# A change to a kernel

A Trainium2 kernel in raw Bass. Each change is traced through the code before it is run; then its result is given, and at the end why.

## The inputs

From the reference program:

~~~python
D_MODEL = 1024
BATCH = 1
SEQ = 256
DEPTH = 1
N_META = 16
BLOCK_Q = 128
EPS = 1e-6
MLA_HEADS = 8
MLA_Q_RANK = 256
MLA_KV_RANK = 256
MLA_NOPE_DIM = 64
MLA_ROPE_DIM = 32
MLA_V_DIM = 64
MLA_QK_DIM = MLA_NOPE_DIM + MLA_ROPE_DIM
ROPE_THETA = 10000.0
DIFF_HEADS = 4
DIFF_HEAD_DIM = 64
DIFF_V_DIM = 2 * DIFF_HEAD_DIM
DIFF_QK_WIDTH = DIFF_HEADS * 2 * DIFF_HEAD_DIM
DIFF_V_WIDTH = DIFF_HEADS * DIFF_V_DIM
NUM_BUCKETS = 32
MAX_DISTANCE = 128
_S1 = MLA_Q_RANK
_S2 = _S1 + MLA_KV_RANK
_S3 = _S2 + MLA_ROPE_DIM
_S4 = _S3 + DIFF_QK_WIDTH
_S5 = _S4 + DIFF_QK_WIDTH
IN_WIDTH = _S5 + DIFF_V_WIDTH
IN_SPLITS = (_S1, _S2, _S3, _S4, _S5)
MIX_WIDTH = MLA_HEADS * MLA_V_DIM + DIFF_V_WIDTH
PEER_HEADS = 8
PEER_N_KEYS = 128
PEER_N_EXPERTS = PEER_N_KEYS * PEER_N_KEYS
PEER_TOPK = 16
PEER_QUERY_DIM = 256
PEER_SUBKEY_DIM = PEER_QUERY_DIM // 2
PEER_CHUNK = 128
N_ATTN_HEADS = 8
HEAD_DIM = 64
ATTN_WIDTH = N_ATTN_HEADS * HEAD_DIM
N_CONV_GROUPS = 8
CONV_GROUP_DIM = 64
def setup_inputs(seed=0):
    out = dict(first_inputs(seed))
    for name, value in second_inputs(seed + 1).items():
        if name != "x":
            out[name + "_2"] = value
    return out
def setup_inputs(seed=0):
    import zlib
    import numpy as np
    out = dict(_drawn_inputs(seed))
    spreads = {}
    factors = {'mla_q_norm': 6.59,
     'mla_kv_norm': 6.169,
     'mla_qk_norm_q': 6.63,
     'mla_qk_norm_k': 6.446,
     'diff_q_norm': 2.882,
     'diff_k_norm': 3.148,
     'diff_subln': 7.587,
     'b_ada_2': 2.935,
     'norm1_g_2': 8.0,
     'norm2_g_2': 8.0,
     'b_merge_2': 22.513,
     'norm3_g_2': 64.0,
     'final_g_2': 7.941,
     'ffn_norm': 3.338,
     'w_attn_out_2': 3.8}
    for name, (base, spread) in spreads.items():
        noise = np.random.default_rng([zlib.crc32(name.encode()), seed]).standard_normal(out[name].shape)
        drawn = base * np.exp(spread * noise) if base else spread * noise
        out[name] = __import__('jax').numpy.asarray(drawn.astype(out[name].dtype))
    for name, factor in factors.items():
        out[name] = (out[name] * factor).astype(out[name].dtype)
    return out
~~~

## The kernel

This version passes the check below. Parts that the changes do not touch are left out, as marked.

~~~python
import math
from contextlib import ExitStack
import numpy as np
import concourse.bass as bass
from concourse import mybir
F32 = mybir.dt.float32
F32R = mybir.dt.float32r
U32 = mybir.dt.uint32
ACT = mybir.ActivationFunctionType
ALU = mybir.AluOpType
AX = mybir.AxisListType.X
P = 128
D = 1024
KD = D // P
SEQ, META = 256, 16
KEYS = META + SEQ
ROWS = (P, P, META)
COL0 = (META, META + P, 0)
QT = 2
EPS = 1e-6
NEG = -1e30
MH, MQR, MKVR, NOPE, ROPE, MV = 8, 256, 256, 64, 32, 64
QK = NOPE + ROPE
HALF = ROPE // 2
DH, DD = 4, 64
DV = 2 * DD
LAMBDA_INIT = 0.8 - 0.6 * math.exp(0.0)
BUCKETS, MAX_DIST = 32, 128
C_C, C_ROPE = 0, MQR + MKVR
C_DQ = C_ROPE + ROPE
C_DK = C_DQ + DH * 2 * DD
C_DV = C_DK + DH * 2 * DD
IN_W = C_DV + DH * DV
PH, NK, TOPK, PQ = 8, 128, 16, 256
SLOTS = PH * TOPK
FF = 2816
FT = FF // P
SH, SD = 8, 64
CW = 512
ADA_W = 256
class Signal:
    def __init__(self, sem):
        self.sem, self.sent = sem, 0
    def mark(self, ins):
        self.sent += 1
        ins.then_inc(self.sem, 1)
    def step(self, eng, ins):
        self.mark(ins)
        eng.wait_ge(self.sem, self.sent)
def bucket_one_hot():
    dist = KEYS - 1 - np.arange(KEYS + SEQ)
    n = np.maximum(dist, 0)
    exact = BUCKETS // 2
    large = exact + (np.log(np.maximum(n, 1).astype(np.float32) / np.float32(exact))
                     / np.float32(math.log(MAX_DIST / exact)) * np.float32(BUCKETS - exact)).astype(np.int32)
    bucket = np.where(n < exact, n, np.minimum(large, BUCKETS - 1))
    return ((bucket[None] == np.arange(BUCKETS)[:, None]) & (dist >= 0)[None]).astype(np.float32)
def rope_table():
    inv = np.float32(10000.0) ** (-np.arange(HALF, dtype=np.float32) / np.float32(HALF))
    ang = np.arange(KEYS, dtype=np.float32)[:, None] * inv[None]
    return np.concatenate([np.cos(ang), np.sin(ang)], 1).astype(np.float32)
def spread(ap, *shape):
    while len(ap.shape) < len(shape):
        ap = ap.unsqueeze(len(ap.shape))
    return ap.to_broadcast(list(shape))
def program(nc, t, out):
    ctx = ExitStack()
    with ctx:
        def sb(name, cols, dt=F32, rows=P):
            return ctx.enter_context(nc.sbuf_tensor(name, [rows, cols], dt))
        def sem(name):
            return ctx.enter_context(nc.semaphore(name))
        def signal(name):
            return Signal(sem(name))
        RING, SLOT = 6, 2048
        hx = sb("hx", QT * D)[:].rearrange("p (t d) -> p t d", t=QT)
# ... lines 77 to 83 left out
        stats = sb("stats", 128)[:]
# ... lines 85 to 91 left out
        small = sb("small", 256)[:]
        def area(tensor, at, cols):
            assert at + cols <= tensor.shape[1]
            return tensor[:, at:at + cols]
# ... lines 96 to 127 left out
        NM = 4
# ... lines 129 to 143 left out
        def table(n, dt=F32, cols=SLOTS):
            at = B0 + 7168 + P * n if n < 15 else C0 + 512 + P * (n - 15) if n < 19 else WR + P * (n - 19)
            tab = area(arena, at, cols)
            return tab if dt == F32 else tab.bitcast(dt)
# ... lines 148 to 155 left out
        GB = 8
# ... lines 157 to 164 left out
        CHUNK = KD // 2 * ADA_W
        ada_chunk = [[(area(ring, Y0 + 1536 + QT * D + KD * SEQ + i * CHUNK, CHUNK) if s == 0 else late[:, 3 * D + i * CHUNK:3 * D + (i + 1) * CHUNK])
                      .rearrange("p (k n) -> p k n", k=KD // 2) for i in range(2)] for s in range(3)]
        uT = area(arena, 0, KD * SEQ).rearrange("p (k n) -> p k n", k=KD)
        nrm = area(arena, 2048, QT * D).rearrange("p (t d) -> p t d", t=QT)
        silu = area(arena, 4096, 2 * SEQ).rearrange("p (b n) -> p b n", b=2)
        hT = area(arena, 4608, 4 * SEQ).rearrange("p (b n) -> p b n", b=4)
        part = area(arena, 5632, D)
        g_final = area(arena, 6656, D)
        at = [7680]
        def mix(cols, *dims):
            piece = area(arena, at[0], cols)
            at[0] += cols
            return piece.rearrange("p (a n) -> p a n", a=dims[0]) if dims else piece
        PAD = SEQ + 2
# ... lines 180 to 182 left out
        ZW = SEQ + P
        zx, zlog, zsp = (mix(4 * ZW, 4) for _ in range(3))
        assert at[0] <= B0
        def rounded(name, base, col, cols):
            return nc.alloc_sbuf_tensor_at(name, [P, cols], F32R, offset=base + 4 * col)[:]
        HI_AT = (7680, 9728, 11776, 13824, 17928, 19976)
# ... lines 189 to 192 left out
        u_lo = rounded("u_lo", arena_at, 0, KD * SEQ).rearrange("p (k n) -> p k n", k=KD)
        u_hi = rounded("u_hi", arena_at, 2048, KD * SEQ).rearrange("p (k n) -> p k n", k=KD)
# ... lines 195 to 199 left out
        psum = [ctx.enter_context(nc.psum_tensor(f"bank{i}", [P, 512], F32)) for i in range(8)]
        LB = 4
# ... lines 202 to 204 left out
        fill_dram = nc.dram_tensor("bias_by_distance", [4, KEYS + SEQ], F32, kind="Internal")
        SKEW = P * (KEYS + SEQ + 1)
        skew_dram = nc.dram_tensor("bias_by_distance_skewed", [DH, SKEW], F32, kind="Internal")
# ... lines 208 to 224 left out
        sums, roots = signal("sums"), signal("roots")
        dve, act = signal("dve"), signal("act")
        gains_ready, fill_ready = signal("gains_ready"), signal("fill_ready")
        xn_ready, c_row_ready = signal("xn_ready"), signal("c_row_ready")
        m_ready, p_ready = signal("m_ready"), signal("p_ready")
        a_ready, y_ready = signal("a_ready"), signal("y_ready")
        dk_ready, dq_ready = signal("dk_ready"), signal("dq_ready")
        head_ready = signal("head_ready")
        lam_sums, lam_exps = signal("lam_sums"), signal("lam_exps")
        stored = sem("stored")
        ld_wq = [sem(f"ld_wq{i}") for i in range(4)]
        ld_keys, ld_gffn = sem("ld_keys"), sem("ld_gffn")
        hn_ready, c_ready = signal("hn_ready"), signal("c_ready")
        ld_ada, ld_ada_bias = [sem(f"ld_ada{i}") for i in range(2)], sem("ld_ada_bias")
        gps, gps_go = signal("gps"), sem("gps_go")
        ada_ready, ada_full, ada_free, mod_ready = (signal(n) for n in ("ada_ready", "ada_full", "ada_free", "mod_ready"))
        hi_ready, lo_ready = signal("hi_ready"), signal("lo_ready")
        mix_hi_ready, mix_lo_ready, conv_in = signal("mix_hi_ready"), signal("mix_lo_ready"), signal("conv_in")
        u_hi_ready, u_split, h_order = signal("u_hi_ready"), signal("u_split"), signal("h_order")
        bests, softs, routed = signal("bests"), signal("softs"), signal("routed")
        rows_ld = [sem(f"rows_ld{i}") for i in range(GB)]
        rows_free = sem("rows_free")
        expert8_ready = signal("expert8_ready")
        n_ready = signal("n_ready")
        u_even, u_odd = signal("u_even"), signal("u_odd")
        flipped = signal("flipped")
        b_sums, b_roots = signal("b_sums"), signal("b_roots")
        w_ld = [sem(f"w_ld{i}") for i in range(RING)]
        gu_full, silu_ready, h_ready, down_done = (signal(n) for n in ("gu_full", "silu_ready", "h_ready", "down_done"))
        ffn_out = signal("ffn_out")
        x_full, x_act, x_dve = signal("x_full"), signal("x_act"), signal("x_dve")
        z_full, z_free, e_ready, sp_ready, prob_ready = (signal(n) for n in ("z_full", "z_free", "e_ready", "sp_ready", "prob_ready"))
        masked = signal("masked")
        log_ready, min_ready, conv_ready, merged_ready = (signal(n) for n in ("log_ready", "min_ready", "conv_ready", "merged_ready"))
        ld_final, out_ready = sem("ld_final"), signal("out_ready")
        dots_ready, acts_ready = signal("dots_ready"), signal("acts_ready")
        STEPS = [(tt, g) for tt in range(QT) for g in range(4)]
        def maps(g):
            return range(4) if g < 2 else range(0, 4, 2)
# ... lines 264 to 273 left out
        for tt in range(3):
            a_jobs += [("q", tt, n) for n in range(2) if tt < QT] + [("kv", tt, n) for n in range(2)]
        a_jobs += [("dv", tt) for tt in range(3)] + [("dkT", tt) for tt in range(3)] + [("dqT", tt) for tt in range(QT)]
        for tt in range(3):
            a_jobs += [("qT", tt, n) for n in range(2) if tt < QT] + [("kT", tt, n) for n in range(2)]
        for i, (tt, g) in enumerate(STEPS):
            a_jobs += [("pT", i, m) for m in maps(g)]
        d_jobs += [("hnT", tt, b) for tt in range(QT) for b in range(2)]
        ADA_JOBS = ("columns", 0, 1)
        a_jobs += [("ada", job) for job in ADA_JOBS]
        a_jobs += [("keysT", n) for n in range(4)]
        QUARTERS = ((0, 1, 2, 3), (3, 2, 1, 0))
        q_jobs = []
        for tt in range(QT):
# ... lines 288 to 292 left out
        def bank_of(job, at, lane):
            return lane[at[job] % LB]
        def open_bank(pe, job, at, lane, free):
            if at[job] >= LB:
                pe.wait_ge(free.sem, at[job] - LB + 1)
            return bank_of(job, at, lane)
        def full_bank(eng, job, at, lane, full):
            eng.wait_ge(full.sem, at[job] + 1)
            return bank_of(job, at, lane)
# ... lines 302 to 310 left out
        ROWS_OF = {("x", 2): META, ("c", 2): META, ("dk", 2): META, ("k", 2): META}
        BLOCKS = FT // 2
        MIX = [("in", n) for n in range(20)] + [("conv", n) for n in range(2)] + [("attn", n) for n in range(2)] + [("out", n) for n in range(4)]
        FIRST = (0, 3 * BLOCKS + len(MIX))
        MIX0 = 3 * BLOCKS
        MIX_COLS = [256 * n for n in (*range(6, 12), *range(0, 6), *range(12, 20))]
# ... lines 317 to 322 left out
        def ffn_slot(f, parity, c):
            return (FIRST[f] + 3 * parity + c) % RING
        def landed(f, i, parity, c):
            return i * 16 + 16 * ((FIRST[f] + 3 * parity + c) // RING + 1)
        def split_count(f, b, c):
            base = f * 3 * BLOCKS
            if isinstance(b, int) and (b == 0 and c < 2 or b == BLOCKS - 1 and c == 2):
                return base + (c + 1 if c < 2 else 3 * BLOCKS)
            return b * 3 + (base + (0, 1, 5)[c])
        IN = 20
        def mix_slot(n):
            return (MIX0 + n) % RING
        def mix_hi_of(n):
            if n < 14:
                return mix_hi[("sga", "sgb")[n % 2]]
            return mix_hi[{14: "conv", 15: "sgb"}.get(n, ("conv", "qk")[n % 2])]
        def each_block(eng, tile, split):
            def both(i, parity, last=False):
                b = i * 2 + parity
                tile(b * 2, 2 * parity)
                if not last:
                    for c in range(2):
                        split(i + 1 if parity else i, 1 - parity, c)
                tile(b * 2 + 1, 2 * parity + 1)
                split(i, parity, 2)
# ... lines 348 to 355 left out
        def _(sp):
# ... lines 357 to 404 left out
            def ffn_loads(f):
                w_gu = t[f"ffn{f + 1}_w_gu_2"][0].rearrange("(k p) n -> p k n", p=P)
                w_down = t[f"ffn{f + 1}_w_down_2"][0].rearrange("(j p) n -> p j n", p=P)
                def block_loads(b, parity, waits):
                    for c in range(3):
                        slot = (FIRST[f] + 3 * parity + c) % RING
                        waits(b, parity, c)
                        dst = w_slots[slot].rearrange("p (k n) -> p k n", k=KD if c < 2 else 2)
                        src = w_gu[:, :, bass.ds(b * 256 + c * FF, 256)] if c < 2 else w_down[:, bass.ds(b * 2, 2), :]
                        sp.dma_start(dst, src).then_inc(w_ld[slot], 16)
                def first(b, parity, c):
                    n = 3 * b + c
                    if f == 0 and n < 2:
                        sp.wait_ge(d_full.sem, d_at["yT", QT - 1, 1] + 1)
                    elif f == 0 and n < 4:
                        sp.wait_ge(hn_ready.sem, QT)
                    elif f == 0:
                        sp.wait_ge(routed.sem, QT)
                    else:
                        mix_slot_used(len(MIX) - RING + n)
                def steady(b, parity, c):
                    if c < 2:
                        sp.wait_ge(gu_full.sem, b * 2 + (f * FT - 2))
                    else:
                        sp.wait_ge(down_done.sem, b * 2 + (f * FT - 2))
# ... lines 430 to 435 left out
            def mix_slot_used(n):
                kind, m = MIX[n]
                job = {"in": ("in", m), "conv": ("ya", 2 * m + 1), "attn": ("yb", 2 * m + 1), "out": ("wo", m)}[kind]
                sp.wait_ge(x_full.sem, x_at[job] + 1)
# ... lines 440 to 454 left out
            for tt in range(QT):
                sp.wait_ge(out_ready.sem, tt + 1)
                sp.dma_start(out[0, tt * P:(tt + 1) * P], nrm[:, tt]).then_inc(stored, 16)
            sp.wait_ge(stored, 16 * QT)
        @block.gpsimd
        def _(pool):
# ... lines 461 to 483 left out
            ADA_OPS = 4
            CHUNKS = D // ADA_W
            def load_ada(s, m, i, half):
                ks = slice(half * KD // 2, (half + 1) * KD // 2)
                gp.dma_start(ada_chunk[s][half], w_ada[:, ks, bass.ds(i * ADA_W + (3 * s + m) * D, ADA_W)]).then_inc(ld_ada[half], 16)
            def sum_ada(s, m, i, half):
                pool.wait_ge(ld_ada[half], i * 16 + ((3 * s + m) * CHUNKS * 16 + 16))
                c = ada_chunk[s][half]
                dst = ada_sum[s][m][:, bass.ds(i * ADA_W, ADA_W)]
                ops = [(c, c, spread(c_act[:, half * KD // 2:(half + 1) * KD // 2], P, KD // 2, ADA_W), ALU.mult)]
                ops += [(c[:, 0:w], c[:, 0:w], c[:, w:2 * w], ALU.add) for w in (2, 1)]
                ops += [(dst, dst, c[:, 0], ALU.add)]
                for n, (o, x, y_, op) in enumerate(ops):
                    if n == ADA_OPS - 1:
                        pool.sem_inc(gps_go, 1)
                    gp.tensor_tensor(o, x, y_, op).then_inc(gps.sem, 1)
                    pool.wait_ge(gps.sem, i * (2 * ADA_OPS) + (gps.sent + half * ADA_OPS + n + 1))
# ... lines 501 to 521 left out
            def final_scale(s):
                if s == 0:
                    pool.wait_ge(a_free.sem, a_at["ada", "columns"] + 1)
                else:
                    pool.wait_ge(ada_free.sem, len(ADA_JOBS) * (s - 1) + 1)
                g = GAIN[f"norm{s + 1}_g_2"]
                gps.step(pool, gp.tensor_scalar(mod[:, s, 1], mod[:, s, 1], 1.0, None, ALU.add))
                mod_ready.mark(gp.tensor_tensor(mod[:, s, 1], mod[:, s, 1], gains[:, g:g + KD], ALU.mult))
# ... lines 530 to 533 left out
            for phase, (src, tt) in enumerate((("peer_u", 0), ("peer_u", 1), ("peer_v", 0), ("peer_v", 1))):
# ... lines 535 to 537 left out
                with gp.Fori(0, SLOTS // (2 * GB)) as i:
                    for half in range(2):
                        first = (i * 2 + (phase * (SLOTS // GB) + half)) * GB
                        pool.wait_ge(rows_free, first + 1)
                        idx = expert8[:, half * GB:(half + 1) * GB]
                        gp.tensor_copy(idx, expert[tt][:, bass.ds((i * 2 + half) * GB, GB)]).then_inc(expert8_ready.sem, 1)
                        pool.wait_ge(expert8_ready.sem, i * 2 + (phase * (SLOTS // GB) + half + 1))
                        for j in range(GB):
                            pool.wait_ge(rows_free, first + (j + 1))
                            pool.wait_ge(routed.sem, tt + 1)
                            gp.indirect_dma_start(out=rows[:, j], out_offset=None, in_=weights,
# ... lines 549 to 554 left out
        def _(sc_e):
            ac = nc.scalar
            def root(name, rows=P):
                k, cols, width = norm_at[name]
                sc_e.wait_ge(sums.sem, k + 1)
                roots.mark(ac.activation(rstd[0:rows, cols], stats[0:rows, cols], ACT.Sqrt, bias=eps[0:rows], scale=1.0 / width))
            def evac(job, pairs, scale=1.0):
                bank = full_bank(sc_e, job, a_at, lane_a, a_full)
                for dst, src in pairs(bank):
                    last = ac.activation(dst, src, ACT.Copy, scale=scale)
                a_free.mark(last)
            ac.dma_start(w_slot[0], t["w_in"][0].rearrange("(k p) n -> p k n", p=P)[:, :, C_C:C_C + 512]).then_inc(ld_c, 16)
            sc_e.wait_ge(consts.sem, 9)
            for tt in range(3):
                root(("x", tt), ROWS[tt])
            sc_e.wait_ge(gains_ready.sem, 1)
            c_ready.mark(ac.activation(c_act, gains[:, GAIN["c_2"]:GAIN["c_2"] + KD], ACT.Silu))
            for tt in range(3):
# ... lines 573 to 589 left out
                    def kv(b):
                        b = b[0:ROWS[tt], :].rearrange("p (h c) -> p h c", h=4)
                        k4 = k_row[0:ROWS[tt], tt].rearrange("p (h c) -> p h c", h=MH)[:, 4 * n:4 * n + 4, 0:NOPE]
                        v4 = v_row[0:ROWS[tt], tt].rearrange("p (h c) -> p h c", h=MH)[:, 4 * n:4 * n + 4]
                        return [(k4, b[:, :, 0:NOPE]), (v4, b[:, :, NOPE:])]
# ... lines 595 to 608 left out
            for tt in range(3):
# ... lines 610 to 615 left out
                for n in range(2):
                    evac(("kT", tt, n), lambda b: [(kT[0:QK, 4 * n:4 * n + 4, COL0[tt]:COL0[tt] + r],
                                                    b[0:QK, 0:4 * r].rearrange("p (h n) -> p h n", h=4))],
                         scale=gains[0:QK, GAIN["mla_qk_norm_k"]:GAIN["mla_qk_norm_k"] + 1])
            sc_e.wait_ge(lam_sums.sem, 1)
            lam_exps.mark(ac.activation(lam[:, 2:4], lam[:, 0:2], ACT.Exp))
            for i in range(len(STEPS) + 1):
                if i < len(STEPS):
                    tt, g = STEPS[i]
                    nk = META + P * (tt + 1)
                    sc_e.wait_ge(m_ready.sem, i + 1)
                    if i >= 2:
                        sc_e.wait_ge(a_full.sem, a_at["pT", i - 2, maps(STEPS[i - 2][1])[-1]] + 1)
                    for m in range(4):
                        last = ac.activation(pb[i % 2][:, m, 0:nk], sc[i % 2][:, m, 0:nk], ACT.Exp,
# ... lines 631 to 633 left out
                if i:
                    tt, g = STEPS[i - 1]
                    if i >= 2:
                        sc_e.wait_ge(d_full.sem, d_at["o", i - 2] + 1)
                    for m in maps(g):
                        s = m
# ... lines 640 to 642 left out
            for job in ADA_JOBS:
                if job == "columns":
                    evac(("ada", job), lambda b: [(mod[:, 0, 0:2], b[:, 0:2 * KD].rearrange("p (m k) -> p m k", m=2))])
                else:
                    evac(("ada", job), lambda b: [(gates[0][:, job * 512:(job + 1) * 512], b[:, :])], scale=0.5)
            root("h1")
            for n in range(4):
                evac(("keysT", n), lambda b: [(keysT[:, 4 * n:4 * n + 4], b[:, :].rearrange("p (s n) -> p s n", s=4))])
            for job in q_jobs:
                what, tt, n = job
                dst = pqT[:, 4 * n:4 * n + 4, P * tt:P * tt + P] if what == "pq" else ps[tt][:, 4 * n:4 * n + 4]
                evac(job, lambda b: [(dst, b[:, :].rearrange("p (s n) -> p s n", s=4))])
            def soft(tt):
                sc_e.wait_ge(bests.sem, tt + 1)
                softs.mark(ac.activation(gate[tt], gate[tt], ACT.Exp))
            for tt in range(QT):
                soft(tt)
            for tt in range(QT):
                sc_e.wait_ge(dots_ready.sem, tt + 1)
                acts_ready.mark(ac.activation(dots[tt], dots[tt], ACT.Gelu))
            def round_slot(f):
                def split(i, parity, c):
                    slot = ffn_slot(f, parity, c)
                    sc_e.wait_ge(w_ld[slot], landed(f, i, parity, c))
                    ac.activation(w_hi[slot], w_slots[slot], ACT.Copy).then_inc(hi_ready.sem, 1)
                return split
            for c in range(2):
                round_slot(0)(0, 0, c)
            def norm_part(s):
                b = slice(2 * s, 2 * s + 2)
                sc_e.wait_ge(b_sums.sem, s + 1)
                b_roots.mark(ac.activation(rstd[:, b], stats[:, b], ACT.Sqrt, bias=eps, scale=1.0 / D))
                if s == 3:
                    return
                sc_e.wait_ge(mod_ready.sem, s + 1)
                for j in (1, 3):
                    sc_e.wait_ge(flipped.sem, 4 * s + j + 1)
                    for k in (2 * j, 2 * j + 1):
                        u_odd.mark(ac.activation(uT[:, k], psum[j][:, (k % 2) * SEQ:(k % 2 + 1) * SEQ], ACT.Identity,
                                                 scale=mod[:, s, 1, k:k + 1], bias=mod[:, s, 0, k:k + 1]))
                sc_e.wait_ge(u_odd.sem, u_odd.sent)
                for j in (1, 3):
                    last = ac.activation(u_hi[:, 2 * j:2 * j + 2], uT[:, 2 * j:2 * j + 2], ACT.Copy)
                u_hi_ready.mark(last)
            def silu_part(f):
                def tile(j, c):
                    sc_e.wait_ge(gu_full.sem, j + (f * FT + 1))
                    if f or not isinstance(j, int) or j >= 2:
                        sc_e.wait_ge(h_ready.sem, j + (f * FT - 1))
                    ac.activation(silu[:, c % 2], psum[c][:, 0:SEQ], ACT.Silu).then_inc(silu_ready.sem, 1)
                each_block(ac, tile, round_slot(f))
            def ada_out(s):
                for n, job in enumerate(ADA_JOBS):
                    sc_e.wait_ge(ada_full.sem, len(ADA_JOBS) * (s - 1) + n + 1)
                    if job == "columns":
                        ada_free.mark(ac.activation(mod[:, s, 0:2], psum[n][:, 0:2 * KD].rearrange("p (m k) -> p m k", m=2), ACT.Copy))
                    else:
                        ada_free.mark(ac.activation(gates[s][:, job * 512:(job + 1) * 512], psum[n][:, :], ACT.Copy, scale=(0.5, 1.0, 0.5)[s]))
            norm_part(0)
            silu_part(0)
            def round_mix(n):
                slot = mix_slot(n)
                sc_e.wait_ge(w_ld[slot], 16 * ((MIX0 + n) // RING + 1))
                if n == 14:
                    sc_e.wait_ge(conv_in.sem, 1)
                mix_hi_ready.mark(ac.activation(mix_hi_of(n), w_slots[slot], ACT.Copy))
            for n in range(2):
# ... lines 710 to 712 left out
            def x_out(n):
                sc_e.wait_ge(x_full.sem, n + 1)
                if n + 2 < IN:
                    round_mix(n + 2)
# ... lines 717 to 731 left out
            def soft_part(r):
                sc_e.wait_ge(min_ready.sem, r + 1)
                act.step(sc_e, ac.activation(zx, zx, ACT.Exp))
                e_ready.mark(ac.activation(zx, zx, ACT.Ln, bias=1.0))
            def prob_part(r):
                sc_e.wait_ge(log_ready.sem, r + 1)
                prob_ready.mark(ac.activation(zx, zlog, ACT.Exp))
            for n in range(6):
# ... lines 740 to 750 left out
            for n in range(14, IN):
                x_out(n)
            sc_e.wait_ge(x_full.sem, x_at["wo", 0] + 1)
            for c in range(2):
                round_slot(1)(0, 0, c)
# ... lines 756 to 760 left out
        def _(pe):
            te = nc.tensor
            def d_bank(job):
                return open_bank(pe, job, d_at, lane_d, d_free)
            def a_bank(job):
                return open_bank(pe, job, a_at, lane_a, a_free)
            def flip(bank, at, src, rows, cols):
                return te.transpose(bank[0:cols, at:at + rows], src, ident[0:rows, 0:rows])
# ... lines 769 to 780 left out
            def chunk(name, rhs, width, tiles):
                for tt in tiles:
                    bank = a_bank((name, tt))
                    pe.wait_ge(d_free.sem, d_at["nT", tt, 1] + 1)
                    for k in range(KD):
                        last = te.matmul(bank[0:ROWS[tt], 0:width], nT[:, k, COL0[tt]:COL0[tt] + ROWS[tt]], rhs[:, k],
                                         start=(k == 0), stop=(k == KD - 1))
                    a_full.mark(last)
# ... lines 789 to 893 left out
            def over_partitions(bank, s, job):
                if job == "columns":
                    for col in range(2 * KD):
                        m, k = divmod(col, KD)
                        last = te.matmul(bank[:, col:col + 1], ada_sum[s][m][:, k * P:(k + 1) * P], ones[:, 0:1], start=True, stop=True)
                    return last
                return te.matmul(bank[:, :], ones, ada_sum[s][2][:, job * 512:(job + 1) * 512], start=True, stop=True)
# ... lines 901 to 944 left out
                                             hnT[:, k, P * tt:P * tt + P], start=(k == 0), stop=(k == KD - 1))
                    else:
                        last = te.matmul(bank[:, j * NK:(j + 1) * NK], pqT[:, 4 * n + j, P * tt:P * tt + P], keysT[:, 4 * n + j], start=True, stop=True)
                a_full.mark(last)
            def transposed_norm(s):
                for j in range(4):
                    for tt in range(QT):
                        if j == 0:
                            pe.wait_ge(n_ready.sem, QT * s + tt + 1)
                    for a in range(2):
                        for tt in range(QT):
                            last = flip(psum[j], a * SEQ + tt * P, nrm[:, tt, (2 * j + a) * P:(2 * j + a + 1) * P], P, P)
                    flipped.mark(last)
                pe.wait_ge(u_even.sem, 4 * (s + 1))
                pe.wait_ge(u_odd.sem, 4 * (s + 1))
                pe.wait_ge(u_split.sem, s + 1)
            THREE = ((0, 0), (0, 1), (1, 0))
            def ffn(f):
                def up(j, c, i):
                    if f or not isinstance(j, int) or j >= 4:
                        pe.wait_ge(h_ready.sem, j + (f * FT - 3))
                    parity = c // 2
                    for w in range(2):
                        if c % 2 == 0:
                            pe.wait_ge(lo_ready.sem, split_count(f, i * 2 + parity, w))
                        slot = ffn_slot(f, parity, w)
                        weight = [x.rearrange("p (k n) -> p k n", k=KD) for x in (w_hi[slot], w_lo[slot])]
                        for k in range(KD):
                            for n, (a, b) in enumerate(THREE):
                                last = te.matmul(psum[c][:, w * SEQ:(w + 1) * SEQ], weight[a][:, k, (c % 2) * P:(c % 2 + 1) * P], (u_hi, u_lo)[b][:, k],
                                                 start=(k == 0 and n == 0), stop=(k == KD - 1 and n == 2), skip_group_check=True)
                    last.then_inc(gu_full.sem, 1)
                def down(j, c, i, first=False, final=False):
                    pe.wait_ge(h_ready.sem, j + (f * FT + 1))
                    parity = c // 2
                    if c % 2 == 0:
                        pe.wait_ge(lo_ready.sem, split_count(f, i * 2 + parity, 2))
                    slot = ffn_slot(f, parity, 2)
                    weight = [x.rearrange("p (j n) -> p j n", j=2) for x in (w_hi[slot], w_lo[slot])]
                    for tt in range(QT):
                        for m, (a, b) in enumerate(THREE):
                            for n in range(2):
                                last = te.matmul(psum[4 + 2 * tt + n][:, :], (h_hi, h_lo)[a][:, c, tt * P:(tt + 1) * P],
                                                 weight[b][:, c % 2, n * 512:(n + 1) * 512],
                                                 start=first and m == 0, stop=final and m == 2, skip_group_check=True)
                    last.then_inc(down_done.sem, 1)
                for j in range(4):
                    up(j, j, 0)
                    if j >= 2:
                        down(j - 2, j - 2, 0, first=(j == 2))
                with te.Fori(1, 5) as i:
                    for c in range(4):
                        up(i * 4 + c, c, i)
                        if c >= 2:
                            down(i * 4 + (c - 2), c - 2, i)
                        else:
                            down(i * 4 + (c - 2), c + 2, i - 1)
                for j in (20, 21):
                    up(j, j % 4, 5)
                    down(j - 2, (j - 2) % 4, 4)
                down(20, 0, 5)
                down(21, 1, 5, final=True)
            def modulation(s):
                pe.wait_ge(ada_ready.sem, s + 1)
                for n, job in enumerate(ADA_JOBS):
                    ada_full.mark(over_partitions(psum[n], s, job))
                pe.wait_ge(ada_free.sem, len(ADA_JOBS) * s)
# ... lines 1012 to 1016 left out
            def x_bank(job):
                n = x_at[job]
                if 4 <= n < 24:
                    pe.wait_ge(x_act.sem, n - 3)
                elif n >= 24:
                    pe.wait_ge(x_dve.sem, n - 23)
                return psum[4 + n % 4]
            def z_bank(job):
                n = z_at[job]
                if n >= 4:
                    pe.wait_ge(z_free.sem, n - 3)
                return psum[n % 4]
            def weight(n, width):
                slot = (MIX0 + n) % RING
                pe.wait_ge(w_ld[slot], 16 * ((MIX0 + n) // RING + 1))
                return w_slots[slot].rearrange("p (k n) -> p k n", k=2048 // width)
            def project(n):
                pe.wait_ge(mix_lo_ready.sem, n + 1)
                w = [x.rearrange("p (k n) -> p k n", k=KD) for x in (mix_hi_of(n), w_lo[mix_slot(n)])]
                u = (u_hi, u_lo)
                bank = x_bank(("in", n))
                for a in range(2):
                    cols = slice(a * P, (a + 1) * P)
                    for k in range(KD):
                        for m, (i, j) in enumerate(THREE):
                            start, stop = k == 0 and m == 0, k == KD - 1 and m == 2
                            if 4 <= n < 6:
                                last = te.matmul(bank[:, a * 256:(a + 1) * 256], u[i][:, k, cols], w[j][:, k], start=start, stop=stop)
                            else:
                                last = te.matmul(bank[:, a * SEQ:(a + 1) * SEQ], w[i][:, k, cols], u[j][:, k], start=start, stop=stop)
                x_full.mark(last)
            def z_maps(r):
                for h in range(4):
                    bank = z_bank(("z", r, h))
                    pair, c = (4 * r + h) // 2, SD * (h % 2)
                    rows_ = slice(c, c + SD)
                    te.matmul(bank[:, 0:SEQ], skT[rows_, pair, 0:P], sqT[rows_, pair], start=True, stop=True)
                    z_full.mark(te.matmul(bank[:, SEQ:ZW], skT[rows_, pair, P:], sqT[rows_, pair, P:], start=True, stop=True))
            def remainders(r):
                pe.wait_ge(sp_ready.sem, r + 1)
                for h in range(4):
                    bank = z_bank(("rem", r, h))
                    te.matmul(bank[:, 0:SEQ], later, zsp[:, h, 0:SEQ], start=True, stop=False, skip_group_check=True)
                    te.matmul(bank[:, P:SEQ], ones, zsp[:, h, SEQ:ZW], start=False, stop=True, skip_group_check=True)
                    z_full.mark(te.matmul(bank[:, SEQ:ZW], later, zsp[:, h, SEQ:ZW], start=True, stop=True, skip_group_check=True))
            def attend(r):
                pe.wait_ge(masked.sem, r + 1)
                bank = z_bank(("o", r))
                for h in range(4):
                    c, at_ = SD * (h % 2), SEQ * (h // 2)
                    vc = slice((4 * r + h) * SD, (4 * r + h + 1) * SD)
                    te.matmul(bank[c:c + SD, at_:at_ + SEQ], sv_row[:, 0, vc], zx[:, h, 0:SEQ], start=True, stop=False, skip_group_check=True)
                    last = te.matmul(bank[c:c + SD, at_ + P:at_ + SEQ], sv_row[:, 1, vc], zx[:, h, SEQ:ZW], start=False, stop=True, skip_group_check=True)
                z_full.mark(last)
# ... lines 1071 to 1113 left out
        def _(ve):
            v = nc.vector
            def take(job):
                return full_bank(ve, job, d_at, lane_d, d_full)
            def step(ins):
                dve.step(ve, ins)
            def sum_squares(name, src, rows=P):
                k, cols, width = norm_at[name]
                n = cols.stop - cols.start
                sq = tmp[0:rows, 0:n * width].rearrange("p (g w) -> p g w", g=n)
                step(v.tensor_tensor(sq, src, src, ALU.mult))
                assert sums.sent == k
                sums.step(ve, v.tensor_reduce(stats[0:rows, cols], sq, AX, ALU.add))
            def invert(name, rows=P):
                k, cols, width = norm_at[name]
                ve.wait_ge(roots.sem, k + 1)
                step(v.reciprocal(rstd[0:rows, cols], rstd[0:rows, cols]))
                return rstd[0:rows, cols]
# ... lines 1132 to 1184 left out
            def half_heads(name, tt, c, ready):
                r = ROWS[tt]
                src = pr[0:r, tt, c:c + 512].rearrange("p (g w) -> p g w", w=DD)
                if ready is None:
                    sum_squares((name, tt), src, r)
                else:
                    ready.mark(v.tensor_tensor(src, src, spread(invert((name, tt), r), r, 8, DD), ALU.mult))
# ... lines 1192 to 1202 left out
            def heads(which, tt):
                row = (q_row if which == "q" else k_row)[0:ROWS[tt], tt]
                return row.rearrange("p (h c) -> p h c", h=MH)
# ... lines 1206 to 1321 left out
            def per_head(tab):
                return tab.rearrange("p (h k) -> p h k", h=PH)
            def top_keys(tt, part):
                segs = range(4 * part, 4 * part + 4)
                ve.wait_ge(a_free.sem, a_at["ps", tt, part] + 1)
                top16([ps[tt][:, s] for s in segs], [top_v[:, s] for s in segs], [top_i[:, s] for s in segs])
            def top_pairs(tt, part):
                pair = top_v.rearrange("p (h s) k -> p h s k", s=2)
                cand = wide[0]
                if part == 0:
                    step(v.tensor_copy(top_f, top_i))
                    step(v.tensor_tensor(cand, spread(pair[:, :, 0], P, PH, TOPK, TOPK),
                                         pair[:, :, 1].unsqueeze(2).to_broadcast([P, PH, TOPK, TOPK]), ALU.add))
                heads = range(4 * part, 4 * part + 4)
                top16([cand[:, h].rearrange("p a b -> p (a b)") for h in heads], [per_head(best)[:, h] for h in heads],
                      [per_head(flat)[:, h] for h in heads])
                if part == 1:
                    bests.mark(v.tensor_tensor(per_head(gate[tt]), per_head(best), spread(per_head(best)[:, :, 0], P, PH, TOPK), ALU.subtract))
            def pick(tt, half):
                idx_pair = top_f.rearrange("p (h s) k -> p h s k", s=2)
                op, arg, dst = ((ALU.logical_shift_right, 4, e_hi), (ALU.bitwise_and, TOPK - 1, e_lo))[half]
                step(v.tensor_scalar(half_i, flat, arg, None, op))
                step(v.tensor_copy(half_f, half_i))
                step(v.tensor_tensor(wide[1], spread(per_head(half_f), P, PH, TOPK, TOPK),
                                     iota16[:, 0:TOPK].unsqueeze(1).unsqueeze(1).to_broadcast([P, PH, TOPK, TOPK]), ALU.is_equal))
                step(v.tensor_tensor(wide[1], wide[1], idx_pair[:, :, half].unsqueeze(2).to_broadcast([P, PH, TOPK, TOPK]), ALU.mult))
                step(v.tensor_reduce(per_head(dst), wide[1], AX, ALU.add))
                if half == 1:
                    step(v.scalar_tensor_tensor(out=e_hi, in0=e_hi, scalar=float(NK), in1=e_lo, op0=ALU.mult, op1=ALU.add))
                    routed.step(ve, v.tensor_copy(expert[tt], e_hi))
            def normalize(tt):
                ve.wait_ge(softs.sem, tt + 1)
                z = slot8[:, 16:16 + PH]
                step(v.tensor_reduce(z, per_head(gate[tt]), AX, ALU.add))
                step(v.reciprocal(z, z))
                step(v.tensor_tensor(per_head(gate[tt]), per_head(gate[tt]), spread(z, P, PH, TOPK), ALU.mult))
            def dot_groups(tt, first, count):
                base = dve.sent
                with v.Fori(0, count) as i:
                    at = i + (tt * GROUPS + first)
                    for j in range(GB):
# ... lines 1363 to 1365 left out
                        v.tensor_tensor_reduce(out=prod[:, j % 2], in0=rows[:, j], in1=hn[:, tt], scale=1.0, scalar=0.0, op0=ALU.mult,
                                               op1=ALU.add, accum_out=slot8[:, j:j + 1]).then_inc(rows_free, 1)
                    ve.wait_ge(rows_free, at * GB + 2 * GB)
                    v.tensor_copy(dots[tt][:, bass.ds((i + first) * GB, GB)], slot8[:, 0:GB]).then_inc(dve.sem, 1)
                    ve.wait_ge(dve.sem, i + (base + 1))
                dve.sent += count
            GROUPS = SLOTS // GB
# ... lines 1373 to 1394 left out
            def lo_slot(f):
                def split(i, parity, c):
                    slot = ffn_slot(f, parity, c)
                    ve.wait_ge(hi_ready.sem, split_count(f, i * 2 + parity, c))
                    v.tensor_tensor(w_lo[slot], w_slots[slot], w_hi[slot].bitcast(F32), ALU.subtract).then_inc(lo_ready.sem, 1)
                return split
            base = dve.sent
            for tt in range(QT):
# ... lines 1403 to 1410 left out
                with v.Fori(0, SLOTS // GB) as i:
                    ve.wait_ge(rows_free, (i + at) * GB + GB)
                    v.tensor_copy(slot8[:, 0:GB], gate[tt][:, bass.ds(i * GB, GB)]).then_inc(dve.sem, 1)
                    ve.wait_ge(dve.sem, i + (base + 1))
                    for j in range(GB):
                        ve.wait_ge(rows_ld[j], (i + at) * 16 + 16)
                        ve.wait_ge(rows_free, (i + at) * GB + (GB + j))
                        v.scalar_tensor_tensor(out=hx[:, tt], in0=rows[:, j], scalar=slot8[:, j:j + 1], in1=hx[:, tt],
                                               op0=ALU.mult, op1=ALU.add).then_inc(rows_free, 1)
                dve.sent += SLOTS // GB
            ve.wait_ge(rows_free, GB + 2 * QT * SLOTS)
            def split_mix(*slots):
                for n in slots:
                    ve.wait_ge(mix_hi_ready.sem, n + 1)
                    slot = mix_slot(n)
                    mix_lo_ready.mark(v.tensor_tensor(w_lo[slot], w_slots[slot], mix_hi_of(n).bitcast(F32), ALU.subtract))
            def norm_rows(s):
                for tt in range(QT):
                    ins = v.tensor_tensor_reduce(out=part, in0=hx[:, tt], in1=hx[:, tt], scale=1.0, scalar=0.0, op0=ALU.mult, op1=ALU.add,
                                                 accum_out=stats[:, 2 * s + tt:2 * s + tt + 1])
                    (step if tt == 0 else lambda x: b_sums.step(ve, x))(ins)
                ve.wait_ge(b_roots.sem, s + 1)
                b = rstd[:, 2 * s:2 * s + 2]
                step(v.reciprocal(b, b))
                if s == 3:
                    ve.wait_ge(ld_final, 16)
                    for tt in range(QT):
                        out_ready.mark(v.scalar_tensor_tensor(out=nrm[:, tt], in0=hx[:, tt], scalar=b[:, tt:tt + 1], in1=g_final, op0=ALU.mult, op1=ALU.mult))
                    return
                for tt in range(QT):
                    n_ready.mark(v.tensor_scalar(nrm[:, tt], hx[:, tt], b[:, tt:tt + 1], None, ALU.mult))
                if s == 1:
                    split_mix(0, 1)
                ve.wait_ge(mod_ready.sem, s + 1)
                if s:
                    ve.wait_ge(ada_free.sem, len(ADA_JOBS) * s)
                for j in (0, 2):
                    ve.wait_ge(flipped.sem, 4 * s + j + 1)
                    for k in (2 * j, 2 * j + 1):
                        u_even.mark(v.tensor_scalar(uT[:, k], psum[j][:, (k % 2) * SEQ:(k % 2 + 1) * SEQ], mod[:, s, 1, k:k + 1],
                                                    mod[:, s, 0, k:k + 1], ALU.mult, ALU.add))
                ve.wait_ge(u_even.sem, u_even.sent)
                ve.wait_ge(flipped.sem, 4 * s + 4)
                for j in (0, 2):
                    last = v.tensor_copy(u_hi[:, 2 * j:2 * j + 2], uT[:, 2 * j:2 * j + 2])
                step(last)
                ve.wait_ge(u_hi_ready.sem, s + 1)
                u_split.mark(v.tensor_tensor(u_lo, uT, u_hi.bitcast(F32), ALU.subtract))
            def add_gated(bank, s, tt, cols):
                w = cols.stop - cols.start
                step(v.tensor_tensor(part[:, 0:w], bank, gates[s][:, cols], ALU.mult))
                return v.tensor_tensor(hx[:, tt, cols], hx[:, tt, cols], part[:, 0:w], ALU.add)
            def ffn_rows(f):
                def tile(j, c):
                    ve.wait_ge(silu_ready.sem, j + (f * FT + 1))
                    if f or not isinstance(j, int) or j >= 4:
                        ve.wait_ge(down_done.sem, j + (f * FT - 3))
                    order = j * 2 + (2 * f * FT)
                    v.tensor_tensor(hT[:, c], silu[:, c % 2], psum[c][:, SEQ:], ALU.mult).then_inc(h_order.sem, 1)
                    ve.wait_ge(h_order.sem, order + 1)
                    v.tensor_copy(h_hi[:, c], hT[:, c]).then_inc(h_order.sem, 1)
                    ve.wait_ge(h_order.sem, order + 2)
                    v.tensor_tensor(h_lo[:, c], hT[:, c], h_hi[:, c].bitcast(F32), ALU.subtract).then_inc(h_ready.sem, 1)
                each_block(v, tile, lo_slot(f))
                ve.wait_ge(down_done.sem, (f + 1) * FT)
                for tt in range(QT):
                    for n in range(2):
                        step(add_gated(psum[4 + 2 * tt + n][:, :], 2 * f, tt, slice(n * 512, (n + 1) * 512)))
                ffn_out.mark(v.tensor_copy(small[:, 0:1], small[:, 1:2]))
            norm_rows(0)
            ffn_rows(0)
            norm_rows(1)
            def scores_out(r):
                for h in range(4):
                    ve.wait_ge(z_full.sem, z_at["z", r, h] + 1)
                    bank = psum[z_at["z", r, h] % 4]
                    v.tensor_scalar(zlog[:, h], bank[:, 0:ZW], SD ** -0.5, 0.0, ALU.mult, ALU.min)
                    z_free.mark(v.tensor_scalar(zsp[:, h], bank[:, 0:ZW], SD ** -0.5, 0.0, ALU.mult, ALU.max))
                ve.wait_ge(z_free.sem, z_free.sent)
                min_ready.mark(v.tensor_tensor(zx, zlog, zsp, ALU.subtract))
            def seen_only(x):
                for c in (0, SEQ):
                    last = v.tensor_tensor(x[:, :, c:c + P], x[:, :, c:c + P], seen.unsqueeze(1).to_broadcast([P, 4, P]), ALU.mult)
                return last
            def softplus(r):
                ve.wait_ge(e_ready.sem, r + 1)
                v.tensor_tensor(zlog, zlog, zx, ALU.subtract)
                step(v.tensor_tensor(zsp, zsp, zx, ALU.add))
                sp_ready.mark(seen_only(zsp))
            def logs(r):
                for h in range(4):
                    ve.wait_ge(z_full.sem, z_at["rem", r, h] + 1)
                    bank = psum[z_at["rem", r, h] % 4]
                    z_free.mark(v.tensor_tensor(zlog[:, h], zlog[:, h], bank[:, 0:ZW], ALU.subtract))
                ve.wait_ge(z_free.sem, z_free.sent)
                log_ready.mark(v.tensor_copy(small[:, 0:1], small[:, 1:2]))
                ve.wait_ge(prob_ready.sem, r + 1)
                masked.mark(seen_only(zx))
            def heads_out(r):
                ve.wait_ge(z_full.sem, z_at["o", r] + 1)
                z_free.mark(v.tensor_copy(oT[:, 2 * r:2 * r + 2], psum[z_at["o", r] % 4][:, :].rearrange("p (a n) -> p a n", a=2)))
# ... lines 1512 to 1556 left out
_INS = ['x', 'meta_tokens', 'rel_bias', 'attn_norm', 'w_in', 'mla_q_norm', 'mla_w_uq', 'mla_kv_norm', 'mla_w_ukv',
# ... lines 1558 to 1562 left out
def kernel(**inputs):
# ... lines 1564 to 1569 left out
    for name in _INS:
        a = _np.ascontiguousarray(inputs[name])
        arrays[f"in_{name}_dram"] = a
        tensors[name] = nc.dram_tensor(f"in_{name}_dram", a.shape, _mybir.dt.from_np(a.dtype), kind="ExternalInput").ap()
    out = nc.dram_tensor("out_0_dram", (1, SEQ, D), _mybir.dt.float32, kind="ExternalOutput").ap()
# ... lines 1575 to 1578 left out
~~~

## The check

Each version is built for the chip and then run in the instruction-level simulator with its race detector on. The run must end, and the outputs must be finite and agree with the reference within bounds. A version can fail by a data race, a semaphore race, a deadlock, NaN or inf, wrong values, a read of memory that it has not written, or a refusal by the build. The simulator fills memory that was never written with NaN and refuses most reads of bytes that still belong to an earlier tile.

## Change 1, to the kernel above

~~~diff
--- before.py
+++ after.py
@@ -240,6 +240,7 @@
         ada_ready, ada_full, ada_free, mod_ready = (signal(n) for n in ("ada_ready", "ada_full", "ada_free", "mod_ready"))
         hi_ready, lo_ready = signal("hi_ready"), signal("lo_ready")
         mix_hi_ready, mix_lo_ready, conv_in = signal("mix_hi_ready"), signal("mix_lo_ready"), signal("conv_in")
+        hx_ready = signal("hx_ready")
         u_hi_ready, u_split, h_order = signal("u_hi_ready"), signal("u_split"), signal("h_order")
         bests, softs, routed = signal("bests"), signal("softs"), signal("routed")
         rows_ld = [sem(f"rows_ld{i}") for i in range(GB)]
@@ -670,6 +671,8 @@
                 round_slot(0)(0, 0, c)
             def norm_part(s):
                 b = slice(2 * s, 2 * s + 2)
+                sc_e.wait_ge(hx_ready.sem, s + 1)
+                act.step(sc_e, ac.activation(nrm[:, 1], hx[:, 1], ACT.Square, accum_out=stats[:, 2 * s + 1:2 * s + 2]))
                 sc_e.wait_ge(b_sums.sem, s + 1)
                 b_roots.mark(ac.activation(rstd[:, b], stats[:, b], ACT.Sqrt, bias=eps, scale=1.0 / D))
                 if s == 3:
@@ -957,7 +960,10 @@
                     flipped.mark(last)
                 pe.wait_ge(u_even.sem, 4 * (s + 1))
                 pe.wait_ge(u_odd.sem, 4 * (s + 1))
-                pe.wait_ge(u_split.sem, s + 1)
+                pe.wait_ge(u_split.sem, 2 * s + 1)
+            def second_half(s, k, first):
+                if first and k == KD // 2:
+                    pe.wait_ge(u_split.sem, 2 * s + 2)
             THREE = ((0, 0), (0, 1), (1, 0))
             def ffn(f):
                 def up(j, c, i):
@@ -970,6 +976,7 @@
                         slot = ffn_slot(f, parity, w)
                         weight = [x.rearrange("p (k n) -> p k n", k=KD) for x in (w_hi[slot], w_lo[slot])]
                         for k in range(KD):
+                            second_half(2 * f, k, isinstance(j, int) and j == 0 and w == 0)
                             for n, (a, b) in enumerate(THREE):
                                 last = te.matmul(psum[c][:, w * SEQ:(w + 1) * SEQ], weight[a][:, k, (c % 2) * P:(c % 2 + 1) * P], (u_hi, u_lo)[b][:, k],
                                                  start=(k == 0 and n == 0), stop=(k == KD - 1 and n == 2), skip_group_check=True)
@@ -1038,6 +1045,7 @@
                 for a in range(2):
                     cols = slice(a * P, (a + 1) * P)
                     for k in range(KD):
+                        second_half(1, k, n == 0 and a == 0)
                         for m, (i, j) in enumerate(THREE):
                             start, stop = k == 0 and m == 0, k == KD - 1 and m == 2
                             if 4 <= n < 6:
@@ -1425,10 +1433,9 @@
                     slot = mix_slot(n)
                     mix_lo_ready.mark(v.tensor_tensor(w_lo[slot], w_slots[slot], mix_hi_of(n).bitcast(F32), ALU.subtract))
             def norm_rows(s):
-                for tt in range(QT):
-                    ins = v.tensor_tensor_reduce(out=part, in0=hx[:, tt], in1=hx[:, tt], scale=1.0, scalar=0.0, op0=ALU.mult, op1=ALU.add,
-                                                 accum_out=stats[:, 2 * s + tt:2 * s + tt + 1])
-                    (step if tt == 0 else lambda x: b_sums.step(ve, x))(ins)
+                hx_ready.mark(v.tensor_copy(small[:, 254:255], small[:, 1:2]))
+                b_sums.step(ve, v.tensor_tensor_reduce(out=part, in0=hx[:, 0], in1=hx[:, 0], scale=1.0, scalar=0.0, op0=ALU.mult,
+                                                       op1=ALU.add, accum_out=stats[:, 2 * s:2 * s + 1]))
                 ve.wait_ge(b_roots.sem, s + 1)
                 b = rstd[:, 2 * s:2 * s + 2]
                 step(v.reciprocal(b, b))
@@ -1455,7 +1462,8 @@
                     last = v.tensor_copy(u_hi[:, 2 * j:2 * j + 2], uT[:, 2 * j:2 * j + 2])
                 step(last)
                 ve.wait_ge(u_hi_ready.sem, s + 1)
-                u_split.mark(v.tensor_tensor(u_lo, uT, u_hi.bitcast(F32), ALU.subtract))
+                for ks in (slice(0, 4), slice(4, 8)):
+                    u_split.mark(v.tensor_tensor(u_lo[:, ks], uT[:, ks], u_hi[:, ks].bitcast(F32), ALU.subtract))
             def add_gated(bank, s, tt, cols):
                 w = cols.stop - cols.start
                 step(v.tensor_tensor(part[:, 0:w], bank, gates[s][:, cols], ALU.mult))
~~~

### Trace

1. Hunks in order.
 - Adds signal `hx_ready`.
 - `norm_part(s)`: ACT waits `hx_ready` >= s+1, then Square of `hx[:, 1]` into `nrm[:, 1]`, with the sum into `stats[:, 2s+1]`, stepped on `act`.
 - `transposed_norm`: the `u_split` target goes from s+1 to 2s+1. New `second_half(s, k, first)` waits for 2s+2 at k == 4.
 - `up`: `second_half(2 * f, k, ...)` before each k. `project`: `second_half(1, k, n == 0 and a == 0)`.
 - `norm_rows`: the two reduces become a marker copy into `small[:, 254:255]` and one reduce of `hx[:, 0]`.
 - `u_split` is now marked twice, for blocks 0:4 and 4:8.

2. Counts of `hx_ready`. DVE runs `norm_rows(0)`, `(1)`, and by the same structure 2 and 3, one mark each, so the values are 1, 2, 3, 4. ACT waits for 1 at s=0, 2 at s=1, 4 at s=3. Could the new wait close a cycle? DVE reaches the marker before its reduce, and the old code made ACT wait at the same place for `b_sums`, which comes later in DVE's stream. The marker depends on nothing from `norm_part(s)`. No cycle.

3. Is `hx[:, 1]` complete when the marker fires? At s=0 DVE has passed `ve.wait_ge(rows_free, GB + 2 * QT * SLOTS)`, which counts every accumulation into `hx`. At s=1 and s=3 the preceding `ffn_rows` uses `step(add_gated(...))` for all four pieces, so each add has been waited for. At s=2 the calls around the mixer output are left out; the old reduce read `hx` at that same point. A marker issued on the strict FIFO DVE queue sits after those adds, but their lines are left out, so s=2 stays the less certain case on the printed lines.

4. Where does the Square's main output land? `nrm` is arena columns 2048..4095, so `nrm[:, 1]` is 3072..4095. `u_hi` is placed at `arena_at` column 2048 for 2048 columns, so these bytes are also `u_hi[:, 4:8]`. Is PE still reading `u_hi`? At s=1, DVE first did `ve.wait_ge(down_done.sem, (f + 1) * FT)` = 22, and the last down follows the last up on PE, whose matmuls complete in program order. At s=3 the target is 44, same argument. At s=2 the in-projections come ahead of the `wo` matmuls whose banks DVE adds into `hx`. The marker passes all of that to ACT.

5. At s=0, older tenants of columns 3072..4095 are in left-out lines. The old code let DVE write `nrm[:, 1]` after `b_roots`, so DVE's knowledge plus ACT's covered every older access. ACT now has its own waits plus DVE's knowledge through the marker: the same set but for ACT's own unwaited instructions, since DVE adds no outside wait between the marker and the old write except `b_roots`, which is ACT's own. For s=3 there is also `ld_final`, but that guards `g_final` at 6656..7679, disjoint from `nrm`.

6. Next writer of `nrm[:, 1]`: DVE's `tensor_scalar` (or the final `scalar_tensor_tensor`). ACT runs `act.step`, which waits for Square to finish, then Sqrt with `b_roots.mark`; DVE waits `b_roots` >= s+1. The write-after-write is ordered.

7. `stats`. DVE writes column 2s, ACT column 2s+1: for s=0, columns 0 and 1; for s=3, columns 6 and 7. Sqrt reads both: `b_sums` covers the first and `act.step` the second. The Trainium skill's VectorE page warns that a ScalarE accumulator output used as the next instruction's operand without a semaphore is stale; the wait inside `act.step` closes that here. The DVE reduce writes `part` (5632..6655), apart from `nrm`. Both engines only read `hx`, in different rows of the tile.

8. Removed `step` for tt=0. It separated two DVE writes of `part`; there is only one now, completed by `b_sums.step`. The following `v.reciprocal(b, b)` still waits for `b_roots`. Nothing loses an order.

9. Operands. Square takes an fp32 SBUF source and destination with 1024 columns and a [128,1] accumulator output, which the Trainium skill's ScalarE page lists as part of ACTIVATE. Scale defaults and the sum of squares matches the reduce it replaces; `1.0 / D` stays in Sqrt.

10. Marker bytes. `small` has 256 columns, so 254 is in bounds. Source `small[:, 1:2]` is also read by the `ffn_out` marker after `ffn_rows(0)`, but who wrote it before `norm_rows(0)`? The printed lines from `norm_rows(0)` through `ffn_rows(0)` write no `small` column 1, so the write had to come earlier. Whether another name owns column 254 is in left-out lines; no printed line shows one.

11. `u_split` values. s=0 gives 1, 2; s=1 gives 3, 4; s=2 gives 5, 6. `transposed_norm` waits for 1, 3, 5. `up` at f=0, j=0, w=0, k=4 waits for 2; f=1 passes s=2 and waits for 6. `project(0)`, a=0, k=4 waits for 4. All increments come from DVE in order, so a target of 2s+1 is met only by the first-half mark of that s.

12. Does anything read blocks 4:8 before the second wait? In `up(0, 0, 0)` k runs 0..3 on `u_hi[:, k]` and `u_lo[:, k]`, covered by the first mark; then k=4 waits. w=1 and j=1 come later on PE. In the Fori, j is no int, so the flag is false and the earlier wait holds. In `project`, a=1 and n>0 follow on the same queue, if n=0 is the first projection, as `mix_lo_ready` >= n+1 and the MIX order suggest. f=1 repeats f=0 with 6.

13. In-place split: `u_lo` and `uT` both sit at arena 0..2047. The first subtract covers bytes 0..4095 per partition, the second 4096..8191. PE reads the first half while DVE writes the second, with no shared bytes. The `u_hi` inputs: DVE's copies (blocks 0,1,4,5) are stepped, ACT's (2,3,6,7) are covered by `u_hi_ready` >= s+1. Both precede both subtracts.

14. PSUM: `up` writes bank 0 right after `transposed_norm`. The `u_even` and `u_odd` waits for 4(s+1) remain, so the evacuations of banks 0..3 are done. The second subtract touches no PSUM, so the earlier PE start brings no bank conflict.

15. Weighing. No certain fault appears. The riskiest new access is the ACT write to `nrm[:, 1]` over `u_hi[:, 4:8]`, closed by `hx_ready` after the `down_done` wait. The other is PE's early start on `u_lo`, closed by the wait for 2s+2 at k=4. Remaining doubt lies in column 254 and the unseen mixer tail. The forecast is that the version passes.

Verdict before the run: it passes the check (chance of passing: 85 in 100).

### Result

The version passed the check.

## Why change 1 passed

A near version failed with a data race:

~~~text
RaceCondition: Single-core race (core 0)
WRITE(small) without proper synchronization with prior op WRITE(small) which is DVE instruction #1473, but this WRITE is only synchronized with DVE instructions through #1472.
Prior Instruction I-7893 : DVE TensorCopy wait:S[dve]>=260 out=[dt.float32@small_set:[[256, 128], [1, 1]]] in=[dt.float32@small_set+1:[[256, 128], [1, 1]]]  update:S[ffn_out]++1
Current Instruction I-7894 : DVE TensorCopy out=[dt.float32@small_set:[[256, 128], [1, 1]]] in=[dt.float32@small_set+1:[[256, 128], [1, 1]]]  update:S[hx_ready]++1
~~~

From that version to this one:

~~~diff
--- before.py
+++ after.py
@@ -1434,5 +1434,5 @@
                     mix_lo_ready.mark(v.tensor_tensor(w_lo[slot], w_slots[slot], mix_hi_of(n).bitcast(F32), ALU.subtract))
             def norm_rows(s):
-                hx_ready.mark(v.tensor_copy(small[:, 0:1], small[:, 1:2]))
+                hx_ready.mark(v.tensor_copy(small[:, 254:255], small[:, 1:2]))
                 b_sums.step(ve, v.tensor_tensor_reduce(out=part, in0=hx[:, 0], in1=hx[:, 0], scale=1.0, scalar=0.0, op0=ALU.mult,
                                                        op1=ALU.add, accum_out=stats[:, 2 * s:2 * s + 1]))
~~~

The new marker in `norm_rows` can be issued directly behind the unwaited marker that ends `ffn_rows`: `ffn_out.mark(v.tensor_copy(small[:, 0:1], small[:, 1:2]))`. `mark` increments a semaphore but adds no wait, so the first copy may be unfinished when the second starts. In the near version both wrote `small[:, 0:1]`. The message names that pair: I-7893 (updates `ffn_out`) and I-7894 (updates `hx_ready`), both DVE TensorCopy to the first column of `small`. DVE was synchronized only through #1472, and the prior write is #1473.

The line that holds here is `hx_ready.mark(v.tensor_copy(small[:, 254:255], small[:, 1:2]))`. Columns 0 and 254 are disjoint, and the shared source column is only read. Successive writes of column 254 are separated by `b_sums.step`, which waits for a later DVE instruction. The rule comes from the message: two DVE writes of the same bytes need a wait or an explicit drain between them. The skill's VectorE page backs the general point for read-after-write only.

The marker still vouches for `hx` at s=1: the four `step(add_gated(...))` calls waited before it, and I-7893 carries `wait:S[dve]>=260`.

In the original kernel no marker stood there. `norm_rows` began with a reduce into `part` under `step`, so `small[:, 0:1]` was not rewritten until after waits.

The trace in hindsight. The forecast was right. Steps 3 to 7 and 11 to 13 close the Square over `nrm[:, 1]`, the split of `stats`, and the two `u_split` marks, whose targets recount to 1, 3, 5 and 2, 4, 6. Step 10 is the deciding place but only half worked: it checked bounds, the source column and possible owners of column 254, and cited the `ffn_out` marker only as a reader of column 1. It never compared destinations or asked whether that unwaited neighbour writes the same bytes.

Steps 3 and 4 for s=2, step 5 for older tenants, step 10 for column 254 and step 12 for the projection order rested on left-out lines. The pass settles these for the simulator only; a chip run was not run.

To carry over. When a dummy copy is added to raise a semaphore, compare its destination bytes with those of the instruction just before it on the same engine, and look for a wait between them; `mark` alone supplies none.
